# A change to a kernel

A Trainium2 kernel in Tile. Each change is traced through the code before it is run; then its result is given, and at the end why.

## The inputs

From the reference program:

~~~python
D_MODEL = 1024
BATCH = 1
SEQ = 512
DEPTH = 1
CHUNK = 64
EPS = 1e-6
A_HEADS = 8
A_DK = 128
A_DV = 256
CONV_W = 4
B_HEADS = 4
B_DK = 256
B_DV = 512
ROPE_BASE = 10000.0
D_FF = 4 * D_MODEL
A_QK = A_HEADS * A_DK
A_V = A_HEADS * A_DV
B_QK = B_HEADS * B_DK
B_V = B_HEADS * B_DV
IN_SIZES = (A_QK, A_QK, A_V, A_V, A_HEADS, A_HEADS, B_QK, B_QK, B_V, B_V, D_MODEL, D_MODEL)
D_IN = sum(IN_SIZES)
kernel_name = "hybrid_gdn_retention_sandwich_block"
_drawn_inputs = setup_inputs
def setup_inputs(seed: int = 0) -> dict:
    key = jax.random.key(seed)
    ks = jax.random.split(key, 16)
    L = DEPTH
    def nrm(k, shape, fan_in):
        return jax.random.normal(k, shape, jnp.float32) * fan_in ** -0.5
    def gain(k, shape):
        return 1.0 + 0.05 * jax.random.normal(k, shape, jnp.float32)
    x = jax.random.normal(ks[0], (BATCH, SEQ, D_MODEL), jnp.float32)
    dt = jnp.exp(jax.random.uniform(ks[8], (L, A_HEADS), jnp.float32,
                                    minval=math.log(1e-3), maxval=math.log(1e-1)))
    dt_bias = dt + jnp.log(-jnp.expm1(-dt))
    a_log = jnp.log(jax.random.uniform(ks[9], (L, A_HEADS), jnp.float32, minval=1.0, maxval=16.0))
    return {
        "x": x,
        "norm_mix_pre": gain(ks[1], (L, D_MODEL)),
        "norm_mix_post": gain(ks[2], (L, D_MODEL)),
        "norm_mlp_pre": gain(ks[3], (L, D_MODEL)),
        "norm_mlp_post": gain(ks[4], (L, D_MODEL)),
        "w_in": nrm(ks[5], (L, D_MODEL, D_IN), D_MODEL),
        "conv_a": nrm(ks[6], (L, CONV_W, 2 * A_QK + A_V), CONV_W),
        "a_log": a_log,
        "dt_bias": dt_bias,
        "norm_a": gain(ks[7], (L, A_DV)),
        "norm_b": gain(ks[10], (L, B_V)),
        "w_br_a": nrm(ks[11], (L, A_V, D_MODEL), A_V),
        "w_br_b": nrm(ks[12], (L, B_V, D_MODEL), B_V),
        "w_out": nrm(ks[13], (L, D_MODEL, D_MODEL), D_MODEL),
        "w_up": nrm(ks[14], (L, D_MODEL, D_FF), D_MODEL),
        "w_down": nrm(ks[15], (L, D_FF, D_MODEL), D_FF),
    }
def setup_inputs(seed=0):
    import zlib
    import numpy as np
    out = dict(_drawn_inputs(seed))
    spreads = {}
    factors = {}
    for name, (base, spread) in spreads.items():
        noise = np.random.default_rng([zlib.crc32(name.encode()), seed]).standard_normal(out[name].shape)
        drawn = base * np.exp(spread * noise) if base else spread * noise
        out[name] = __import__('jax').numpy.asarray(drawn.astype(out[name].dtype))
    for name, factor in factors.items():
        out[name] = (out[name] * factor).astype(out[name].dtype)
    return out
~~~

## The kernel

This version passes the check below. Parts that the changes do not touch are left out, as marked.

~~~python
import itertools
from contextlib import ExitStack
import numpy as np
import concourse.bass as bass
import concourse.tile as tile
from concourse import mybir
from concourse._compat import with_exitstack
F32 = mybir.dt.float32
F32R = mybir.dt.float32r
I32 = mybir.dt.int32
BF16 = mybir.dt.bfloat16
AF = mybir.ActivationFunctionType
ALU = mybir.AluOpType
PSUM = bass.MemoryType.PSUM
DRAM = bass.MemoryType.DRAM
P = 128
T = 512
D = 1024
# ... lines 19 to 22 left out
OFF_GA, OFF_GBR = 12304, 13328
# ... lines 24 to 26 left out
def shape_constants():
# ... lines 28 to 36 left out
    same = (s // 64) == (t // 64)
    past = (s // 64) < (t // 64)
    dist = np.where(same, np.abs(t - s), t - s).astype(np.float64)
    dec = []
# ... lines 41 to 43 left out
    decay = np.stack(dec).astype(np.float32)
# ... lines 45 to 50 left out
def hybrid_block_kernel(ctx: ExitStack, tc: tile.TileContext, a: dict, out: bass.AP):
    nc = tc.nc
    x_d = a["x"][0]
    w_in = a["w_in"][0]
    w_br = [a["w_br_a"][0], a["w_br_b"][0]]
    w_out, w_up, w_down = a["w_out"][0], a["w_up"][0], a["w_down"][0]
    cp = ctx.enter_context(tc.tile_pool(name="cp", bufs=1))
    ring = ctx.enter_context(tc.tile_pool(name="ring", bufs=3))
# ... lines 59 to 65 stand in the diff
    sm = ctx.enter_context(tc.tile_pool(name="sm", bufs=2))
    psm = ctx.enter_context(tc.tile_pool(name="psm", bufs=4, space=PSUM))
    psx = ctx.enter_context(tc.tile_pool(name="psx", bufs=4, space=PSUM))
    dr = ctx.enter_context(tc.tile_pool(name="dr", bufs=2, space=DRAM))
    def mm3(ps, lhs, rhs, first, last):
        lh, ll = lhs
        rh, rl = rhs
        nc.tensor.matmul(ps, lh, rh, start=first, stop=False)
        nc.tensor.matmul(ps, lh, rl, start=False, stop=False)
        nc.tensor.matmul(ps, ll, rh, start=False, stop=last)
    def weights(src, k0, nk, c0, ncols, keep=None, paced=True):
        n = nk * ncols
        i = next(loads)
        pool, tag = raw_pools[i % len(raw_pools)]
        raw = pool.tile([P, 1024], F32, tag=tag, name="raw", bufs=2)
        load = nc.sync.dma_start(
            raw[:, :n].rearrange("p (k c) -> p k c", k=nk),
            src[k0 * P : (k0 + nk) * P, c0 : c0 + ncols].rearrange("(k p) c -> p k c", p=P),
        )
        if paced and i >= 13 and len(trickle) > later_copies[0]:
            copy_block(load)
        with ExitStack() as behind:
            for mark in marks if i < 9 else ():
                behind.enter_context(tc.issue_after(mark.ins))
            return split_weights(raw, n, nk, keep, ahead[0] if i >= 6 else 0)
    def copy_block(load):
        sums, part, k = trickle.pop(0)
        with tc.issue_after(load.ins):
            sums.copy(part, k)
    def split_weights(raw, n, nk, keep=None, ahead=200):
        if keep is None:
            hi = ring.tile([P, 1024], F32R, tag="whi", name="whi")
# ... lines 98 to 107 left out
    class BlockSums:
        def __init__(self, src, c1, c2, tag):
            def block(kh, c):
                return src[4 * kh * P : 4 * (kh + 1) * P, c : c + 512].rearrange("(k p) c -> p k c", p=P)
            self.w12, self.first = block(0, c2), [block(0, c1), block(0, c1), block(1, c2), block(1, c1)]
            self.t = [dr.tile([P, 4, 512], F32, tag=f"{tag}{i}", name="sums", bufs=1) for i in range(4)]
            trickle.extend((self, i, k) for i in (2, 1, 3, 0) for k in (0, 2))
        def copy(self, i, k):
            nc.sync.dma_start(self.t[i][:, k : k + 2, :], self.first[i][:, k : k + 2, :])
        def adds(self):
            for i, k in ((2, 0), (1, 0), (3, 0), (2, 2), (1, 2), (3, 2), (0, 0), (0, 2)):
                src = (self.w12, self.t[2], self.w12, self.t[1])[i]
                yield self.t[i][:, k : k + 2, :], src[:, k : k + 2, :]
        def weights(self, i, ks):
            return block_weights(self.t[i - 1][:, 2 * ks : 2 * ks + 2, :])
    def block_weights(block):
        n = next(loads)
        pool, tag = raw_pools[n % len(raw_pools)]
# ... lines 126 to 142 stand in the diff
        nc.vector.tensor_tensor(a22, a21, a22, ALU.subtract)
# ... lines 144 to 150 stand in the diff
    def bank(pool):
        if pool is psx:
            return [psx.tile([P, T], F32, tag="dl", name="dl", bufs=3) for _ in range(2)]
        return [psm.tile([P, T], F32, tag="mm", name="mm") for _ in range(2)]
    def block_products(src, sums, product):
# ... lines 156 to 162 left out
    def seven(src, c1, c2, sums, product, temp, out):
# ... lines 164 to 208 left out
    def feature_major(src, xs, c0, ncols, kts, krow0=0):
        nf = ncols // P
        pss = [psm.tile([P, xs[0].shape[2]], F32, tag="mm", name="mm") for _ in range(nf)]
        step = 1024 // ncols
        for k0 in range(0, kts, step):
            wh, wl = weights(src, krow0 + k0, step, c0, ncols)
            for f in range(nf):
                fs = slice(f * P, (f + 1) * P)
                for kk in range(step):
                    kt = k0 + kk
                    mm3(
                        pss[f],
                        (wh[:, kk, fs], wl[:, kk, fs]),
                        (xs[0][:, kt, :], xs[1][:, kt, :]),
                        kt == 0,
                        kt == kts - 1,
                    )
        return pss
    def token_major(src, lhs, c0, kts, krow0=0):
        pss = [psm.tile([P, T], F32, tag="mm", name="mm") for _ in range(4)]
        for k0 in range(0, kts, 2):
            wh, wl = weights(src, krow0 + k0, 2, c0, 512)
            for t in range(4):
                tt = slice(t * P, (t + 1) * P)
                for kk in range(2):
                    kt = k0 + kk
                    mm3(
                        pss[t],
                        [x[:, tt] for x in lhs(kt)],
                        (wh[:, kk, :], wl[:, kk, :]),
                        kt == 0,
                        kt == kts - 1,
                    )
        return pss
# ... lines 243 to 250 left out
        for _ in range(3):
# ... lines 252 to 256 left out
        nc.scalar.activation(hi, ps, AF.Copy, scale=scale)
# ... lines 258 to 265 left out
    def transpose(ps, src):
        nc.tensor.transpose(ps, src, ident)
    xs = [act.tile([P, 8, T], F32R, tag="actT", name="actT") for _ in range(2)]
# ... lines 269 to 283 left out
    def rows_to_features(xn, t, dst):
        tt = slice(t * P, (t + 1) * P)
        for half in range(2):
            ps = psx.tile([P, 4, P], F32, tag="dl", name="tr", bufs=3)
            for kk in range(4):
                k = half * 4 + kk
                transpose(ps[:, kk, :], xn[:, k * P : (k + 1) * P])
# ... lines 291 to 305 stand in the diff
        nc.vector.memset(ones, 1.0)
        first = xp.tile([1, 1], F32, name="first", bufs=1)
# ... lines 308 to 311 left out
        pw = psm.tile([P, T], F32, tag="mm", name="warm")
# ... lines 313 to 315 left out
        k_acc = cp.tile([P, 4, D], F32R, tag="acc", name="keep")
        kept = [(k_acc[:, 2 * i, :], k_acc[:, 2 * i + 1, :]) for i in range(2)]
        for _ in range(2):
            w = act.tile([P, 2, D], F32R, tag="og", name="keep")
            kept.append((w[:, 0, :], w[:, 1, :]))
        xts, raws = [], []
        for pair in range(2):
# ... lines 323 to 337 left out
        pv = psx.tile([P, 4, P], F32, tag="dl", name="tr", bufs=3)
# ... lines 339 to 359 left out
            return [psx.tile([P, 2, 256], F32, tag="dl", name="tr", bufs=3) for _ in range(n)]
        def to_features(t, xn, pss, transpose=transpose, ks=range(8)):
            for k in ks:
                transpose(pss[k % 4][:, k // 4, t % 2 * P : t % 2 * P + P], xn[:, k * P : (k + 1) * P])
        def features(pair, k, pss, pin):
            tt = slice(256 * pair, 256 * pair + 256)
            ps, w = pss[k % 4][:, k // 4, :], wf[:, k : k + 1]
            pin(nc.scalar.activation(xs[0][:, k, tt], ps, AF.Copy, scale=w))
            pin(nc.vector.scalar_tensor_tensor(xs[1][:, k, tt], ps, w, xs[0][:, k, tt], ALU.mult, ALU.subtract))
# ... lines 369 to 384 left out
        pss = banks(3) + [psx.tile([P, 2, 256], F32, tag="tr", name="tr", bufs=1)]
# ... lines 386 to 393 left out
        first_keys = [psm.tile([P, T], F32, tag="mm", name="mm") for _ in range(4)]
# ... lines 395 to 424 left out
        pss = banks(3)
# ... lines 426 to 432 left out
        raw = ring.tile([P, 1024], F32, tag="raw", name="raw", bufs=2).rearrange("p (k c) -> p k c", k=8)
        nc.sync.dma_start(raw, w_in[:, OFF_BA : OFF_BA + P].rearrange("(k p) c -> p k c", p=P))
        next(loads)
        ba_w = ring.tile([P, 1024], F32R, tag="whi", name="whi").rearrange("p (k c) -> p k c", k=8)
# ... lines 437 to 459 left out
        pba = psx.tile([P, T], F32, tag="tr", name="pba", bufs=1)
        order = (0, 4, 1, 5, 2, 6, 3, 7)
# ... lines 462 to 472 left out
        pv = psx.tile([P, 4, P], F32, tag="dl", name="tr", bufs=3)
# ... lines 474 to 477 left out
    pa2 = delta_rule.enter_context(tc.tile_pool(name="pa2", bufs=1))
    class Clock:
        def __init__(self):
            self.now = self.vec = self.tr = 0.0
            self.events = {}
            self.chains = []
        def matmul(self, *args, **kwargs):
            m = tc.keep_in_program_order(nc.tensor.matmul(*args, **kwargs))
            n = args[2].free_size() if hasattr(args[2], "free_size") else int(np.prod(args[2].shape[1:]))
            if args[1].dtype == F32R:
                self.now += 0.0135 + n / 2400
            else:
                self.now += 0.006 + 4 * n / 2400
            return m
        def transpose(self, ps, src, by=None):
            tc.keep_in_program_order(nc.tensor.transpose(ps, src, ident if by is None else by))
            self.now += 0.109
        def vector(self, us, after=0.0):
            self.vec = max(self.vec, self.now + after) + us
            return self.vec - self.now
        def bank(self):
            while self.tr > self.now:
                yield self.tr - self.now
        def done(self, name, after=0.0):
            self.events[name] = self.now + after
        def start(self, chain, after=0.0):
            self.chains.append([self.now + after, chain])
        def ready(self, wait):
            if isinstance(wait, str):
# ... lines 507 to 542 left out
    clock = Clock()
    def product_features(src, xs, c0, ncols, kts, krow0, finish):
        nf = ncols // P
        pss = [psm.tile([P, T], F32, tag="mm", name="mm") for _ in range(nf)]
# ... lines 547 to 564 left out
    def product_tokens(src, c0, kts, finish):
        pss = [psm.tile([P, T], F32, tag="mm", name="mm") for _ in range(4)]
        for k0 in range(0, kts, 2):
            clock.vector(1.2)
            wh, wl = weights(src, k0, 2, c0, 512)
            for t in range(4):
                tt = slice(t * P, (t + 1) * P)
                for kk in range(2):
                    kt = k0 + kk
# ... lines 574 to 578 left out
                if k0 + 2 == kts:
                    finish(t, pss[t])
                yield
    def token_bank():
        return psx.tile([P, 4, P], F32, tag="tr", name="tr", bufs=1)
    def chain_bank():
        return psx.tile([P, 4, P], F32, tag="dl", name="dl", bufs=3)
    scratch = pa2.tile([P, T + 16], F32, tag="vn", name="scratch")
# ... lines 587 to 593 stand in the diff
            nc.scalar.copy(baT[:, i * 256 : i * 256 + 256], pba[0:32, i * 256 : i * 256 + 256])
        yield 1.5
        pb = chain_bank()
# ... lines 597 to 631 left out
        sums, totals = (pg[:, i, 0:32].rearrange("p (h c) -> p h c", c=4) for i in range(2))
# ... lines 633 to 658 left out
    def gated_features(o_t, norms, tb=None):
        og = [act.tile([P, 4, T], F32R, tag="og", name="og") for _ in range(2)]
        for f in range(4):
            ps = psx.tile([P, 4, P], F32, tag="tr", name="tr", bufs=1)
            for t in range(4):
                transpose(ps[:, t, :], o_t.feature(t, f))
            split_from(ps.rearrange("p t c -> p (t c)"), og[0][:, f, :], og[1][:, f, :], norms(f))
# ... lines 666 to 672 stand in the diff
        def __call__(self, t):
            return self.rows(t)
    def conv_silu(ps, ch, y, th=None):
        def tap(j):
            return convw[:, j * 32 + ch : j * 32 + ch + 1]
        with tc.high_priority(CONV_PRIO):
            nc.scalar.activation(y, ps, AF.Copy, scale=tap(3))
# ... lines 680 to 688 left out
    def to_tokens(src, bank=token_bank):
        pt = bank()
        for c in range(4):
            clock.transpose(pt[:, c, :], src[:, c * P : (c + 1) * P])
        return pt
    def sum_squares(pt, dst):
        for c in range(4):
# ... lines 696 to 718 stand in the diff
        mt = acc_tile = None
        ssks = [pa2.tile([P, 16], F32, name=f"ssk{g4}") for g4 in range(2)]
        def key_tile(h, ps, th=None):
            conv_silu(ps, 8 + h, kf[:, h, :], th)
            yield clock.vector(2.7, 0.9) + CONV_US + 0.6
            pt = to_tokens(kf[:, h, :], chain_bank)
            with tc.high_priority(KEY_PRIO):
# ... lines 726 to 728 left out
        def keys_chain(g4):
# ... lines 730 to 733 left out
            ns = slice(16 * g4, 16 * g4 + 16)
# ... lines 735 to 748 left out
                pk = psx.tile([P, 4, P], F32, tag="dl", name="dl", bufs=3)
# ... lines 750 to 761 left out
        def base_inverse():
            yield "mt0"
            mrb = act.tile([P, 2, 1024], F32, tag="og", name="mrb")
# ... lines 765 to 770 left out
            rn = act.tile([P, 32, 64], F32, tag="og", name="rn")
# ... lines 772 to 774 left out
            with tc.high_priority(INV_PRIO):
# ... lines 776 to 783 left out
                for j in range(31):
# ... lines 785 to 796 left out
                    for p in parts:
                        r = rb3[:, j + 1 + p.start : j + 1 + p.stop, 0:ni]
                        nc.vector.tensor_tensor(r, r, t3[:, p], ALU.subtract)
                nc.vector.transpose(rn[:, :, 0:32].rearrange("p n c -> p c n"), rb3.rearrange("p c i -> p i c"))
                nc.scalar.copy(rn[blocks[1], :, 32:64], rn[blocks[1], :, 0:32])
# ... lines 802 to 808 stand in the diff
            ys = [y.rearrange("p (n c) -> p n c", n=8) for h in (1, 0) for y in (rn_all[1][:, h, 0:512], rn_all[1][:, h, 512:1024])]
            pairs = [(slice(b, b + 32), slice(b + 32, b + 64)) for b in (0, 64)]
            def bank(w):
                ps = psx.tile([P, T], F32, tag="dl", name="dl", bufs=3)
                return ps[:, : 8 * w].rearrange("p (n c) -> p n c", n=8)
            for (m0, ns, rn), y in zip(groups, ys):
                p1 = bank(32)
# ... lines 816 to 852 left out
        vts, qfs, rqs, rows_of, ogs, zzs = {}, {}, {}, {}, {}, {}
# ... lines 854 to 872 left out
            qf = qfs[g2] = pa2.tile([P, 2, T], F32, tag="qf", name="qf", bufs=3)
# ... lines 874 to 883 left out
                pk = psx.tile([P, 4, P], F32, tag="dl", name="dl", bufs=3)
# ... lines 885 to 898 left out
                def finish(f, ps):
                    clock.start(value_chain(g2, f, ps))
# ... lines 901 to 908 left out
                def finish(f, ps):
                    pss[f] = ps
                    if f == 1:
                        clock.start(query_chain(g2, pss))
# ... lines 913 to 917 left out
                def finish(t, ps):
                    with tc.issue_after(exps[-1].ins):
                        nc.scalar.activation(zz[:, t, :], ps, AF.Silu)
# ... lines 921 to 998 left out
        def gate_chain(g2):
            yield f"z{g2}"
            if g2:
                yield f"ya{g2 - 1}"
            vt, zz, rstd = vts[g2], zzs[g2], rows_of[g2]
            for hh in range(2):
                for t in range(4):
                    ap = vt[:, 2 * hh : 2 * hh + 2, t, :]
                    nc.vector.scalar_tensor_tensor(
# ... lines 1008 to 1015 stand in the diff
            for f in range(4):
                yield from clock.bank()
# ... lines 1018 to 1020 left out
                clock.tr = clock.now + TR_US
                hi, lo = og[0][:, f, :], og[1][:, f, :]
                scale = na[:, f % 2 : f % 2 + 1]
                nc.scalar.activation(hi, ps.rearrange("p t c -> p (t c)"), AF.Copy, scale=scale)
                ya_marks.append(
                    nc.vector.scalar_tensor_tensor(
                        lo, ps.rearrange("p t c -> p (t c)"), scale, hi, ALU.mult, ALU.subtract
                    )
# ... lines 1029 to 1034 stand in the diff
            for g2 in range(4):
                for f in range(4):
                    yield f"v{g2}{f}"
# ... lines 1038 to 1043 stand in the diff
                for j in (1, 3):
                    second_half(f, (j,))
# ... lines 1046 to 1048 left out
        def second_keys_filler():
            ths = act.tile([P, 4, T], F32, tag="og", name="th")
            def finish(f, ps):
                clock.start(key_tile(4 + f, ps, ths[:, f, :]))
            for half in range(2):
                yield from product_features(
                    w_in, xs, OFF_KA + 512 + half * 256, 256, 8, 0, lambda f, ps: finish(2 * half + f, ps)
# ... lines 1056 to 1058 left out
        for step in first_keys_filler():
            while any(clock.ready(c[0]) <= clock.now for c in clock.chains):
# ... lines 1061 to 1066 stand in the diff
        clock.start(delta_chain())
        clock.run(
# ... lines 1069 to 1087 left out
        prev = ogs[3]
        ahead[0] = 200
    with tc.tile_pool(name="pb", bufs=1) as pb_:
        rope = pb_.tile([P, 2, T], F32, name="rope")
# ... lines 1092 to 1105 stand in the diff
                    row = 2 * th + t
                    if ch:
                        nc.vector.tensor_tensor(g[:, row, :], ps[t], u[t], op)
                        out2(row)
                    elif u is None:
                        out1(row, ps[t])
                    else:
                        nc.vector.tensor_tensor(u[t], ps[t], u[t], op)
                        out1(row, u[t])
            seven(w_in, c1, c2, sums, token_product(quarters), tmp, out)
        def rotary(pss, dst):
# ... lines 1117 to 1122 left out
            nc.vector.tensor_tensor(r[0], r[0], r[1], ALU.subtract)
            nc.vector.tensor_tensor(r[2], r[2], r[3], ALU.add)
            for i in range(2):
                nc.scalar.copy(dst[0][:, i, :], r[2 * i])
                nc.vector.tensor_tensor(dst[1][:, i, :], r[2 * i], dst[0][:, i, :], ALU.subtract)
# ... lines 1128 to 1135 stand in the diff
            qs, ks = [qs[:, 0], qs[:, 1]], [ks[:, 0], ks[:, 1]]
            rotary(pss, qs)
            rotary(feature_major(w_in, xs, OFF_KB + h * 256, 256, 8), ks)
            if h == 0:
                ya_marks.append(ya_partial(3, prev))
# ... lines 1141 to 1144 left out
                ps = psx.tile([P, T], F32, tag="dl", name="dl", bufs=3)
# ... lines 1146 to 1161 left out
        def features(h, rows):
            return gated_features(rows, lambda f: nb[:, 4 * h + f : 4 * h + f + 1])
        def outputs(h, scs):
            vs = [pb_.tile([P, 4, T], F32R, tag=f"vr{i}", name="vr") for i in range(2)]
            gs = pb_.tile([P, 4, T], F32, tag="kr", name="gs")
# ... lines 1167 to 1172 left out
            o = pb_.tile([P, 4, T], F32, tag="qr", name="o")
            ss = pb_.tile([P, 4], F32, tag="oss", name="oss")
            for j in range(4):
                ps = psx.tile([P, T], F32, tag="dl", name="dl", bufs=3)
# ... lines 1177 to 1186 left out
                nc.scalar.activation(tmp("osq"), ps, AF.Square, accum_out=ss[:, j : j + 1])
            v = pb_.tile([P, 4], F32, tag="ov", name="ov")
            nc.vector.tensor_scalar(v, ss, 1.0 / 512, EPS, ALU.mult, ALU.add)
            rstd = rsqrt(v, 4, "b")
            for t in range(4):
                nc.vector.scalar_tensor_tensor(
# ... lines 1193 to 1255 stand in the diff
            w = pm.tile([P, D], F32, tag=tag, name=tag)
            rows_in.append(nc.gpsimd.dma_start(w, vec.partition_broadcast(P)))
            return w
        wpost = broadcast_row(a["norm_mix_post"][0], "post")
# ... lines 1260 to 1268 stand in the diff
                    hs = slice(half * 512, half * 512 + 512)
                    mm3(pss[i][half], lhs(kt, tiles[i]), (wh[:, 0, hs], wl[:, 0, hs]), kt == 0, kt == 7)
                if len(tiles) == 2:
                    for kt in range(8):
                        if kt == 6 and len(raw_pools) == 1:
                            raw_pools.append((pm, "raw"))
                        kept[kt] = weights(src, krow0 + kt, 1, 0, D, keeps(kt))
# ... lines 1276 to 1310 left out
            return [halves(act.tile([P, 4, T], F32R, tag="og", name="keep")) for _ in range(2)]
        def four_keeps(pool, tag):
            w = pool.tile([P, 4, D], F32R, tag=tag, name="keep")
# ... lines 1314 to 1316 left out
        def mix_done(t, ps):
            xn = add_normed(t, ps, wpost)
            y = norm_halves([(x2[:, t, hs], lambda half: None) for hs in hss])
            for half in range(2):
                hs = hss[half]
                nc.vector.scalar_tensor_tensor(xn[:, hs], x2[:, t, hs], y, wmlp[:, hs], ALU.mult, ALU.mult)
            rows_to_features(xn, t, hn)
        keeps = [None] * 3 + og_keeps() + s4_keep() + four_keeps(pm, "r4")
        row_tiles(
            w_out,
            lambda kt, t: [m[:, kt, t * P : (t + 1) * P] for m in mix],
# ... lines 1328 to 1333 stand in the diff
                nc.vector.tensor_tensor(r, ps, u, op)
                ps = r
            nc.scalar.activation(r, ps, AF.Relu)
            nc.scalar.activation(r, r, AF.Square)
            return split(r, dst) if dst else None
# ... lines 1339 to 1346 stand in the diff
                og = [act.tile([P, 2, 4, 256], F32R, tag="og", name="ffq") for _ in range(2)]
                a2 = act.tile([P, 2, 2, 4, 256], F32R, tag="actT", name="ffq")
                self.a2 = a2
                self.dst = {
                    "11": [og[0][:, 0], og[0][:, 1]],
                    "12": [a2[:, 0, 0], a2[:, 1, 0]],
                    "22": [a2[:, 0, 1], a2[:, 1, 1]],
                }
                self.last = grp == 3
                if self.last:
                    self.dst["21"] = [og[1][:, 0], og[1][:, 1]]
                else:
                    s23 = act.tile([P, 2, 2, 4, 256], F32R, tag="actT", name="ffq")
                    s4 = pm.tile([P, 2, 4, 256], F32R, tag="s4", name="ffq")
                    for i, s in enumerate((og[1], s23[:, 0], s23[:, 1], s4)):
                        self.dst[f"s{i + 1}"] = [s[:, 0], s[:, 1]]
            def fs(self, name, f):
                return [w[:, f : f + 2, :] for w in self.dst[name]]
            def take(self, kh, f, ps, th=None):
# ... lines 1366 to 1372 left out
                else:
                    square_relu(ps.rearrange("p (h t) -> p h t", h=2), r, None)
                    for th in range(2):
                        name = f"{th + 1}1"
                        if name in self.dst:
                            split(r[:, th], [w[:, f, :] for w in self.dst[name]])
            def first_sums(self, f):
                fs = slice(f, f + 2)
                r11, r21, r22 = self.r[:, 0, 0, fs, :], self.r[:, 0, 1, fs, :], self.r[:, 1, 1, fs, :]
# ... lines 1382 to 1388 stand in the diff
                nc.vector.tensor_tensor(self.r[:, 1, 0], self.r[:, 1, 0], self.r[:, 0, 0], ALU.add)
                split(self.r[:, 1, 0], self.dst["s4"])
        def seven_down(grp, x):
            src = w_down[grp * D : (grp + 1) * D, :]
            plain, summed = block_products(src, down_sums[grp], token_product(x))
            p1, u2 = ([pm.tile([P, T], F32, tag="u", name=n, bufs=4) for _ in range(2)] for n in ("p1", "u2"))
            def add(th, ch, parts, op=ALU.add, new=False):
                with tc.high_priority(400 if new else 0):
                    for t in range(2):
                        dst = facc[:, 2 * th + t, hss[ch]]
# ... lines 1399 to 1424 left out
            add(1, 1, p1, ALU.subtract)
# ... lines 1426 to 1428 left out
            add(0, 1, u2, ALU.subtract)
        facc = pm.tile([P, 4, D], F32, tag="facc", name="facc")
# ... lines 1431 to 1437 stand in the diff
                        with tc.high_priority(150 * half):
# ... lines 1439 to 1444 stand in the diff
                seven_down(grp, sq.dst)
            else:
                wk = four_keeps(act, "actT") + s4_keep()
                for i in range(2):
                    h = pm.tile([P, 8, T], F32R, tag=f"hn{i}", name="keep").rearrange("p k t -> p (k t)")
                    wk += [(h[:, j * 1024 : j * 1024 + 1024], h[:, j * 1024 + 1024 : j * 1024 + 2048]) for j in (0, 2)]
                wk += four_keeps(pm, "r4")[:1]
                def ff_tile(kt, t):
                    tt = slice((t % 2) * P, (t % 2 + 1) * P)
                    return [w[:, kt % 4, tt] for w in sq.dst[f"{t // 2 + 1}{kt // 4 + 1}"]]
                def ff_done(t, ps):
                    parts = [facc[:, t, hs] for hs in hss]
                    for half in range(2):
                        nc.vector.tensor_tensor(parts[half], parts[half], ps[half], ALU.add)
                    add_normed(t, parts, wpost)
# ... lines 1460 to 1466 stand in the diff
]
def kernel(**inputs):
    import concourse.bacc as _bacc
    from concourse.bass_utils import run_bass_kernel_spmd as _run
# ... lines 1471 to 1484 left out
~~~

## The check

Each version is built for the chip and then run in the instruction-level simulator with its race detector on. The run must end, and the outputs must be finite and agree with the reference within bounds. A version can fail by a data race, a semaphore race, a deadlock, NaN or inf, wrong values, a read of memory that it has not written, or a refusal by the build. The simulator fills memory that was never written with NaN and refuses most reads of bytes that still belong to an earlier tile. Tile gives a tile its slot at its first write; tiles of one tag take their slots in the order in which the code first writes them, while other ready work may be reordered; a deadlock over slots is found when the kernel is built.

## Change 1, to the kernel above

~~~diff
--- before.py
+++ after.py
@@ -59,7 +59,7 @@
     raw_pools = [(ring, "raw")]
     loads = itertools.count()
     trickle = []
-    later_copies = [24]
+    later_copies = [32]
     ahead = [200]
     marks = []
     act = ctx.enter_context(tc.tile_pool(name="act", bufs=2))
@@ -126,17 +126,19 @@
         raw = pool.tile([P, 1024], F32, tag=tag, name="raw", bufs=2)
         nc.sync.dma_start(raw.rearrange("p (k c) -> p k c", k=2), block)
         return split_weights(raw, 1024, 2)
+    ga_sums = BlockSums(w_in, OFF_GA, OFF_GA + 512, "ga")
     vg_sums = [BlockSums(w_in, OFF_VB + h * 512, OFF_GB + h * 512, f"vg{h}") for h in range(4)]
+    gb_sums = BlockSums(w_in, OFF_GBR, OFF_GBR + 512, "gb")
     down_sums = [BlockSums(w_down[grp * D : (grp + 1) * D, :], 0, 512, f"dn{grp}") for grp in range(3)]
-    adds = itertools.chain.from_iterable(sums.adds() for sums in vg_sums + down_sums)
+    adds = itertools.chain.from_iterable(sums.adds() for sums in [ga_sums] + vg_sums + [gb_sums] + down_sums)
     def add_blocks(mark, n):
         with tc.issue_after(mark.ins):
             for dst, src in itertools.islice(adds, n):
                 tc.keep_in_program_order(nc.gpsimd.dma_start(dst, src, accum_op=ALU.add))
     def quarter(xs, kh, th):
         return [x[:, 4 * kh : 4 * kh + 4, 256 * th : 256 * th + 256] for x in xs]
-    def sum_quarters(xs, full, sums, quarters):
-        a11, a12, a21, a22 = full
+    def sum_quarters(xs, full, form, quarters):
+        (a22, a11), a21, a12 = full
         for a, (kh, th) in ((a21, (0, 1)), (a22, (1, 1)), (a11, (0, 0)), (a12, (1, 0))):
             h, l = quarter(xs, kh, th)
             nc.vector.tensor_tensor(a, h, l, ALU.add)
@@ -144,7 +146,8 @@
         nc.vector.tensor_tensor(a21, a11, a21, ALU.subtract)
         nc.vector.tensor_tensor(a11, a22, a11, ALU.subtract)
         nc.vector.tensor_tensor(a12, a12, a11, ALU.add)
-        for i, (a, s) in enumerate(zip((a22, a11, a21, a12), sums)):
+        for i, a in enumerate((a22, a11, a21, a12)):
+            s = form(i)
             nc.scalar.copy(s[:, 0], a)
             nc.vector.tensor_tensor(s[:, 1], a, s[:, 0], ALU.subtract)
             quarters[f"s{i + 1}"] = [s[:, 0], s[:, 1]]
@@ -291,15 +294,32 @@
             ks = slice(half * 4, half * 4 + 4)
             nc.scalar.copy(dst[0][:, ks, tt], ps)
             nc.vector.tensor_tensor(dst[1][:, ks, tt], ps, dst[0][:, ks, tt], ALU.subtract)
+    forms = ExitStack()
+    pf = forms.enter_context(tc.tile_pool(name="pf", bufs=1))
+    class Halves:
+        def __init__(self, n, tiles):
+            self.n, self.tiles = n, tiles
+        def __getitem__(self, key):
+            p, n, *rest = key
+            i = (n.start if isinstance(n, slice) else n) // self.n
+            o = i * self.n
+            n = slice(n.start - o, n.stop - o) if isinstance(n, slice) else n - o
+            return self.tiles[i][(p, n, *rest)]
+    def two_halves(pool, name, tag, n, width):
+        return Halves(n, [
+            pf.tile([P, n, width], F32, tag=tag, name=name),
+            pool.tile([P, n, width], F32, name=name),
+        ])
     delta_rule = ExitStack()
     pa = delta_rule.enter_context(tc.tile_pool(name="pa", bufs=1))
-    kf = pa.tile([P, 8, T], F32, name="kf")
-    kd = pa.tile([P, 32, P], F32, name="kd")
-    rt = pa.tile([P, 32, P], F32, name="rt")
+    kf = two_halves(pa, "kf", "f0", 4, T)
+    kd = two_halves(pa, "kd", "f1", 16, P)
+    rt = two_halves(pa, "rt", "f2", 16, P)
     rinv = pa.tile([P, 32], F32, name="rinv")
     br = pa.tile([P, 32], F32, name="br")
     brd = pa.tile([P, 32], F32, name="brd")
-    nc.gpsimd.memset(rt, 0.0)
+    for i in range(2):
+        nc.gpsimd.memset(rt.tiles[i], 0.0)
     with tc.tile_pool(name="xp", bufs=2) as xp:
         warm = xp.tile([P, T], BF16, name="warm", bufs=1)
         nc.vector.memset(warm, 0.0)
@@ -587,7 +607,7 @@
     g_d = dr.tile([32, P], F32, tag="g", name="g_d", bufs=1)
     exps = []
     pool_marks = []
-    dall = pa2.tile([P, 32, P], F32, name="dall")
+    dall = two_halves(pa2, "dall", "f3", 16, P)
     def small_chain():
         baT = pa2.tile([32, T], F32, tag="st", name="baT")
         for i in range(2):
@@ -666,7 +686,7 @@
         return og
     def branch_partial(w, og, krow0):
         for half in range(2):
-            yield half, feature_major(w, og, half * 512, 512, 4, krow0)
+            yield half, token_major(w, lambda kt: [o[:, kt, :] for o in og], half * 512, 4, krow0)
     class Rows:
         def __init__(self, rows, feature):
             self.rows, self.feature = rows, feature
@@ -696,23 +716,58 @@
             junk = sm.tile([P, 480], BF16, tag="junk", name="junk", bufs=1)[:, :P]
             nc.scalar.activation(junk, pt[:, c, :], AF.Square, accum_out=dst[:, c : c + 1])
     ya_marks = []
+    quarters = {"11": quarter(xs, 0, 0), "12": quarter(xs, 1, 0), "22": quarter(xs, 1, 1)}
+    def acc_rows(t, half):
+        return acc_t[:, t, half * 512 : half * 512 + 512]
     def ya_partial(g2, og):
-        for half, pss in branch_partial(w_br[0], og, 4 * g2):
-            for f in range(4):
-                dst = acc[:, half * 4 + f, :]
-                with tc.high_priority(300):
-                    added = nc.vector.tensor_tensor(dst, dst, pss[f], ALU.add)
+        for half in range(2):
+            ws = []
+            for pair in range(2):
+                pss = bank((psx, psm)[pair])
+                for j in range(2):
+                    if not pair:
+                        ws.append(weights(w_br[0], 4 * g2 + 2 * j, 2, half * 512, 512))
+                    wh, wl = ws[j]
+                    for i in range(2):
+                        tt = slice((2 * pair + i) * P, (2 * pair + i + 1) * P)
+                        for kk in range(2):
+                            kt = 2 * j + kk
+                            mm3(
+                                pss[i], [o[:, kt, tt] for o in og], (wh[:, kk, :], wl[:, kk, :]), kt == 0, kt == 3
+                            )
+                for i in range(2):
+                    dst = acc_rows(2 * pair + i, half)
+                    with tc.high_priority(300):
+                        added = nc.vector.tensor_tensor(dst, dst, pss[i], ALU.add)
         return added
     def ya_filler(g2):
         def make():
-            for quarter in range(4):
-                def finish(f, ps, quarter=quarter):
-                    dst = acc[:, quarter * 2 + f, :]
-                    if g2 == 0:
-                        nc.scalar.copy(dst, ps)
-                    else:
-                        nc.vector.tensor_tensor(dst, dst, ps, ALU.add)
-                yield from product_features(w_br[0], ogs[g2], quarter * 256, 256, 4, 4 * g2, finish)
+            og = ogs[g2]
+            for half in range(2):
+                ws = []
+                for pair in range(2):
+                    pss = [psm.tile([P, T], F32, tag="mm", name="mm") for _ in range(2)]
+                    for j in range(2):
+                        if not pair:
+                            clock.vector(1.2)
+                            ws.append(weights(w_br[0], 4 * g2 + 2 * j, 2, half * 512, 512))
+                        for i in range(2):
+                            t = 2 * pair + i
+                            tt = slice(t * P, (t + 1) * P)
+                            for kk in range(2):
+                                kt = 2 * j + kk
+                                for q in range(3):
+                                    clock.matmul(
+                                        pss[i], og[q // 2][:, kt, tt], ws[j][q % 2][:, kk, :],
+                                        start=kt + q == 0, stop=kt == 3 and q == 2,
+                                    )
+                            if j:
+                                dst = acc_rows(t, half)
+                                if g2 == 0:
+                                    nc.scalar.copy(dst, pss[i])
+                                else:
+                                    nc.vector.tensor_tensor(dst, dst, pss[i], ALU.add)
+                            yield
             clock.done(f"ya{g2}")
         return make
     with delta_rule:
@@ -802,7 +857,9 @@
                 wide = mb.rearrange("p (n c) -> p n c", c=32)
                 nc.vector.transpose(wide.rearrange("p n c -> p c n"), rb3)
                 for b in (1, 3, 0, 2):
-                    nc.scalar.copy(rt[blocks[b], :, blocks[b]], wide[blocks[b]])
+                    for i in range(2):
+                        ns = slice(16 * i, 16 * i + 16)
+                        nc.scalar.copy(rt[blocks[b], ns, blocks[b]], wide[blocks[b], ns])
             clock.done("inverse", INV_US)
         def double_blocks():
             groups = [(m0, slice(m0, m0 + 8), rn_all[0][:, m0 : m0 + 8, :]) for m0 in (0, 8, 16, 24)]
@@ -1008,8 +1065,8 @@
                         ap, ap, rstd[:, hh * 4 + t : hh * 4 + t + 1], zz[:, t, hh * 256 : hh * 256 + 256].rearrange("p (a n) -> p a n", a=2),
                         ALU.mult, ALU.mult,
                     )
-            if g2 in (1, 2):
-                add_blocks(ya_marks[-1], 8 + 2 * g2)
+            if g2:
+                add_blocks(ya_marks[-1], (0, 14, 14, 12)[g2])
             clock.done(f"gate{g2}")
             yield GATE_US
             og = ogs[g2] = [act.tile([P, 4, T], F32R, tag="og", name="og") for _ in range(2)]
@@ -1029,6 +1086,14 @@
                 )
                 yield FEAT_US
             clock.done(f"og{g2}")
+        def feature_sums():
+            x = pf.tile([P, 2, 4, 256], F32, tag="f3", name="full")
+            y = pf.tile([P, 2, 4, 256], F32, tag="f2", name="full")
+            z = pa2.tile([P, 2, T], F32, tag="qf", name="full", bufs=3)
+            def form(i):
+                return pf.tile([P, 2, 4, 256], F32R, tag=f"f{(0, 1, 3, 2)[i]}", name="xsum")
+            full = (x[:, 0], x[:, 1]), y[:, 0], z.rearrange("p a (k t) -> p (a k) t", k=2)
+            sum_quarters(xs, full, form, quarters)
         def delta_chain():
             yield "inverse"
             yield from double_blocks()
@@ -1038,6 +1103,8 @@
                 yield f"q{g2}"
                 yield from recurrence(g2)
                 clock.start(gate_chain(g2))
+                if g2 == 1:
+                    feature_sums()
         def first_keys_filler():
             ths = pa2.tile([P, 4, T], F32, tag="zz", name="th")
             for f in range(4):
@@ -1061,6 +1128,7 @@
                 clock.step(next(c for c in clock.chains if clock.ready(c[0]) <= clock.now))
         acc = cp.tile([P, 8, T], F32, tag="acc", name="acc")
         mt = acc.rearrange("p k t -> p (k t)").rearrange("p (n c) -> p n c", c=P)
+        acc_t = acc.rearrange("p k t -> p (k t)").rearrange("p (t d) -> p t d", t=4)
         clock.start(keys_chain(0))
         clock.start(keys_chain(1))
         clock.start(base_inverse())
@@ -1092,14 +1160,9 @@
         nc.gpsimd.dma_start(rope, a["c_rope"])
         cos, sin = rope[:, 0, :], rope[:, 1, :]
         accb = acc
-        ya_d = dr.tile([P, 8, T], F32, tag="ya", name="ya_d", bufs=1)
+        ya_d = dr.tile([P, 4, D], F32, tag="ya", name="ya_d", bufs=1)
         def tmp(name):
             return pb_.tile([P, T], F32, tag="tm", name=name, bufs=8)
-        quarters = {"11": quarter(xs, 0, 0), "12": quarter(xs, 1, 0), "22": quarter(xs, 1, 1)}
-        def feature_sums():
-            full = [pb_.tile([P, 2, 4, 256], F32, tag=f"vr{i}", name="full") for i in range(2)]
-            sums = [pb_.tile([P, 2, 4, 256], F32R, tag=f"xs{i}", name="xsum") for i in range(4)]
-            sum_quarters(xs, [f[:, i] for f in full for i in range(2)], sums, quarters)
         def values_and_gates(sums, c1, c2, g, out1, out2):
             def out(th, ch, ps, u=None, op=None):
                 for t in range(2):
@@ -1128,8 +1191,8 @@
         def scores(h, rows):
             dec = pb_.tile([P, T], F32, tag="dec", name="dec")
             decay = nc.gpsimd.dma_start(dec, a["c_decay"][h])
-            if h:
-                add_blocks(decay, (8, 2, 4)[h - 1])
+            if h > 1:
+                add_blocks(decay, 8)
             pss = feature_major(w_in, xs, OFF_QB + h * 256, 256, 8)
             og = features(h - 1, rows) if rows else None
             qs, ks = (pb_.tile([P, 2, 2, T], F32R, tag=nm, name=nm) for nm in ("qr", "kr"))
@@ -1193,63 +1256,84 @@
                     o[:, t, :], o[:, t, :], rstd[:, t : t + 1], gs[:, t, :], ALU.mult, ALU.mult
                 )
             return Rows(None, lambda t, f: o[:, t, f * P : (f + 1) * P])
-        def gate_product(off, half):
-            return feature_major(w_in, xs, off + half * 512, 512, 8)
+        def gate_unit(sums, off, gated):
+            def out(th, ch, ps, u=None, op=None):
+                for t in range(2):
+                    src = ps[t]
+                    if u is not None:
+                        src = tmp("g_s") if th and ch else u[t]
+                        with tc.high_priority(400):
+                            nc.vector.tensor_tensor(src, ps[t], u[t], op)
+                    gated(2 * th + t, ch, src)
+            seven(w_in, off, off + 512, sums, token_product(quarters), tmp, out)
         rows = None
         for h in range(4):
             scs, og = scores(h, rows)
             if h == 0:
-                with tc.issue_after(ya_marks[-1].ins):
-                    feature_sums()
-                for half in range(2):
-                    pss = gate_product(OFF_GA, half)
-                    for f in range(4):
-                        ta = tmp("g_t")
-                        nc.scalar.activation(ta, pss[f], AF.Tanh, scale=0.5)
-                        dst = acc[:, half * 4 + f, :]
-                        nc.vector.scalar_tensor_tensor(dst, ta, 1.0, dst, ALU.add, ALU.mult)
-                    nc.gpsimd.dma_start(ya_d[:, half * 4 : half * 4 + 4, :], acc[:, half * 4 : half * 4 + 4, :])
+                def gate_a(t, half, src):
+                    ta = tmp("g_t")
+                    nc.scalar.activation(ta, src, AF.Tanh, scale=0.5)
+                    dst = acc_rows(t, half)
+                    nc.vector.scalar_tensor_tensor(dst, ta, 1.0, dst, ALU.add, ALU.mult)
+                gate_unit(ga_sums, OFF_GA, gate_a)
+                for t in range(4):
+                    nc.gpsimd.dma_start(ya_d[:, t, :], acc_t[:, t, :])
             else:
                 for half, pss in branch_partial(w_br[1], og, 4 * (h - 1)):
-                    for f in range(4):
-                        dst = accb[:, half * 4 + f, :]
+                    for t in range(4):
+                        dst = acc_rows(t, half)
                         if h == 1:
-                            nc.scalar.copy(dst, pss[f])
+                            nc.scalar.copy(dst, pss[t])
                         else:
-                            nc.vector.tensor_tensor(dst, dst, pss[f], ALU.add)
+                            nc.vector.tensor_tensor(dst, dst, pss[t], ALU.add)
             if h == 0:
                 raw_pools.append((pb_, "ych"))
-                later_copies[0] = 0
+                later_copies[0] = 16
             rows = outputs(h, scs)
-        gates = []
-        ya = []
-        for half in range(2):
-            ya.append(pb_.tile([P, 4, T], F32, tag=f"xs{2 + half}", name="ya"))
-            kept = nc.gpsimd.dma_start(ya[half], ya_d[:, half * 4 : half * 4 + 4, :])
-        add_blocks(kept, 10)
-        for half in range(2):
-            pss = gate_product(OFF_GBR, half)
-            if half == 0:
-                og = features(3, rows)
-            tbt = pb_.tile([P, 4, T], F32, tag=f"xs{half}", name="tb")
-            for f in range(4):
-                nc.scalar.activation(tbt[:, f, :], pss[f], AF.Tanh, scale=0.5)
-            gates.append(tbt)
-            for f in range(4):
-                ft = half * 4 + f
-                m = accb[:, ft, :]
-                nc.vector.scalar_tensor_tensor(m, tbt[:, f, :], 1.0, m, ALU.add, ALU.mult)
-                nc.vector.tensor_tensor(m, m, ya[half][:, f, :], ALU.add)
+        og = features(3, rows)
+        ya, gates = [], []
+        for i in range(2):
+            ya.append(pb_.tile([P, 2, D], F32, tag=f"vr{i}", name="ya"))
+            kept = nc.gpsimd.dma_start(ya[i], ya_d[:, 2 * i : 2 * i + 2, :])
+            gates.append(pb_.tile([P, 2, D], F32, tag=("qr", "kr")[i], name="tb"))
+        def gate_b(t, half, src):
+            hs = slice(half * 512, half * 512 + 512)
+            tb = gates[t // 2][:, t % 2, hs]
+            nc.scalar.activation(tb, src, AF.Tanh, scale=0.5)
+            m = acc_rows(t, half)
+            nc.vector.scalar_tensor_tensor(m, tb, 1.0, m, ALU.add, ALU.mult)
+            nc.vector.tensor_tensor(m, m, ya[t // 2][:, t % 2, hs], ALU.add)
+        gate_unit(gb_sums, OFF_GBR, gate_b)
+        kept = []
+        for i in (1, 0, 3, 2):
+            keep = None
+            if i != 2:
+                w = pf.tile([P, 2, D], F32R, tag=f"f{i}", name="keep")
+                keep = w[:, 0, :], w[:, 1, :]
+            kept.append(weights(w_br[1], 12 + len(kept), 1, 0, D, keep))
         mix = [act.tile([P, 8, T], F32R, tag="actT", name="actT") for _ in range(2)]
-        for half, pss in branch_partial(w_br[1], og, 12):
-            for f in range(4):
-                ft = half * 4 + f
-                m = gates[half][:, f, :]
-                nc.vector.scalar_tensor_tensor(m, m, 1.0, pss[f], ALU.add, ALU.mult)
-                nc.vector.tensor_tensor(m, m, accb[:, ft, :], ALU.add)
-                nc.scalar.activation(mix[0][:, ft, :], m, AF.Copy, scale=0.5)
-                nc.vector.scalar_tensor_tensor(mix[1][:, ft, :], m, 0.5, mix[0][:, ft, :], ALU.mult, ALU.subtract)
+        for pair in (1, 0):
+            pss = [[psm.tile([P, T], F32, tag="mm", name="mm") for _ in range(2)] for _ in range(2)]
+            for i in range(2):
+                t = 2 * pair + i
+                tt = slice(t * P, (t + 1) * P)
+                for half in range(2):
+                    hs = slice(half * 512, half * 512 + 512)
+                    for kt in range(4):
+                        mm3(
+                            pss[i][half], [o[:, kt, tt] for o in og], [w[:, 0, hs] for w in kept[kt]], kt == 0, kt == 3
+                        )
+                    m = gates[pair][:, i, hs]
+                    nc.vector.scalar_tensor_tensor(m, m, 1.0, pss[i][half], ALU.add, ALU.mult)
+                    nc.vector.tensor_tensor(m, m, acc_rows(t, half), ALU.add)
+                    ps = psx.tile([P, 4, P], F32, tag="dl", name="tr", bufs=3)
+                    for f in range(4):
+                        transpose(ps[:, f, :], m[:, f * P : (f + 1) * P])
+                    fs = slice(half * 4, half * 4 + 4)
+                    nc.scalar.activation(mix[0][:, fs, tt], ps, AF.Copy, scale=0.5)
+                    nc.vector.scalar_tensor_tensor(mix[1][:, fs, tt], ps, 0.5, mix[0][:, fs, tt], ALU.mult, ALU.subtract)
         raw_pools.pop()
+    forms.close()
     with tc.tile_pool(name="pm", bufs=1) as pm:
         rows_in = []
         def broadcast_row(vec, tag):
@@ -1260,9 +1344,9 @@
         wmlp = broadcast_row(a["norm_mlp_pre"][0], "wmlp")
         x2 = acc.rearrange("p k t -> p (k t)").rearrange("p (t d) -> p t d", t=4)
         hn = [pm.tile([P, 8, T], F32R, tag=f"hn{i}", name="hn") for i in range(2)]
-        def row_tiles(src, lhs, krow0, keeps, done):
+        def row_tiles(src, lhs, krow0, keeps, done, order):
             kept = {}
-            for tiles in ((0, 1), (2,), (3,)):
+            for tiles in order:
                 pss = [[psm.tile([P, T], F32, tag="mm", name="mm") for _ in range(2)] for _ in tiles]
                 def product(i, half, kt):
                     wh, wl = kept[kt]
@@ -1328,6 +1412,7 @@
             0,
             lambda kt: keeps[kt],
             mix_done,
+            ((2, 3), (0,), (1,)),
         )
         def square_relu(ps, r, dst, u=None, op=None):
             if u is not None:
@@ -1339,8 +1424,7 @@
         def split(r, dst):
             return nc.scalar.copy(dst[0], r), nc.vector.tensor_tensor(dst[1], r, dst[0], ALU.subtract)
         wpost = broadcast_row(a["norm_mlp_post"][0], "post")
-        with tc.issue_after(rows_in[1].ins):
-            add_blocks(residual, 10)
+        later_copies[0] = 8
         class Squares:
             def __init__(self, grp):
                 self.r = pm.tile([P, 2, 2, 4, 256], F32, tag="r4", name="r4")
@@ -1382,7 +1466,7 @@
                 nc.vector.tensor_tensor(r22, r21, r22, ALU.subtract)
                 nc.vector.tensor_tensor(r21, r11, r21, ALU.subtract)
                 nc.vector.tensor_tensor(r11, r22, r11, ALU.subtract)
-                split(r11, self.fs("s2", f))
+                self.sums_mark = split(r11, self.fs("s2", f))[0]
             def other_sums(self):
                 split(self.r[:, 1, 1], self.dst["s1"])
                 split(self.r[:, 0, 1], self.dst["s3"])
@@ -1431,7 +1515,7 @@
         for grp in range(4):
             sq = Squares(grp)
             for half in range(2):
-                for th in (None,) if grp or half else (0, 1):
+                for th in (None,) if grp or half else (1, 0):
                     tt = slice(0, T) if th is None else slice(256 * th, 256 * th + 256)
                     pss = feature_major(w_up, [h[:, :, tt] for h in hn], grp * 1024 + half * 512, 512, 8)
                     for f in range(4):
@@ -1439,6 +1523,9 @@
                             sq.take(half, f, pss[f], th)
                             if half and f % 2 and not sq.last:
                                 sq.first_sums(f - 1)
+            if grp < 2:
+                later_copies[0] = 0
+                add_blocks(sq.sums_mark, 8)
             if not sq.last:
                 sq.other_sums()
             if grp < 3:
@@ -1460,7 +1547,7 @@
                     for half in range(2):
                         eng = nc.scalar if half else nc.sync
                         eng.dma_start(out[0, t * P : (t + 1) * P, hss[half]], x2[:, t, hss[half]])
-                row_tiles(w_down, ff_tile, grp * 8, lambda kt: wk[kt], ff_done)
+                row_tiles(w_down, ff_tile, grp * 8, lambda kt: wk[kt], ff_done, ((0, 1), (2,), (3,)))
 _INS = [
     "x", "norm_mix_pre", "norm_mix_post", "norm_mlp_pre", "norm_mlp_post", "w_in", "conv_a", "a_log",
     "dt_bias", "norm_a", "norm_b", "w_br_a", "w_br_b", "w_out", "w_up", "w_down",
~~~

### Trace

1. Hunks in order.
- `later_copies` goes from 24 to 32.
- `ga_sums` and `gb_sums` join the DRAM block sums. `sum_quarters` takes `form(i)` and a regrouped `full`.
- `pf` is a new pool with tags f0..f3. `Halves` splits `kf`, `kd`, `rt` and `dall` between `pf` and `pa`/`pa2`.
- `branch_partial`, `ya_partial` and `ya_filler` become token-major into `acc_t`.
- `rt` is written in halves, and the `add_blocks` counts change.
- `feature_sums` moves into `delta_chain`, reusing f0..f3 and `qf`.
- The gates use `seven`. The last branch product uses kept weights and transposes.
- `row_tiles` takes an order, the th order flips, and the last adds follow `sums_mark`.

2. Do copies and adds balance? There are nine `BlockSums` (ga, four vg, gb, three dn), so 72 copies and 72 adds. The adds come as 14+14+12 = 40 at gates 1..3, 8+8 at h=2,3, and 8+8 at grp 0,1, total 72. The first 40 are ga plus vg, then gb, dn0, dn1, dn2. Each set is added before its `seven`: gb before the last gate, dn0 before grp 0, dn1 in grp 0, dn2 in grp 1.

3. Does each copy precede its add in the code? An accumulate into an uncopied DRAM tile would read NaN.
- A load covers 128x1024 weights. Gate 1 waits for z1 and ya0, so at least k 8, ba 1, v 8, q 4, z 8 and ya 4 = 33 loads are issued. Those with `i >= 13` number 20.
- Fourteen adds are ga's eight and vg0's first six. The sixth is (3,2), whose copy is vg0's sixth, so 14 copies are needed.
- Gate 2 has at least 47 loads, 34 eligible. Its adds reach (2,2) of vg2, the third being (3,0), so 29 copies are needed.
- Gate 3 has 61 loads, 48 eligible, and 40 copies are allowed by `> later_copies[0]` with 72-32. All 40 are done.

This rests on those loads keeping the default `paced=True`; some callers are left out.

4. Later copies. After h=0 the threshold is 16. Scores and branch of h=1 give 2+2+4 = 8 loads even without the ones inside `outputs`, so gb's eight are ready at h=2, and dn0's eight likewise at h=3. With threshold 8, grp 0's `w_up` issues 8+4 loads, so dn1 is copied before `add_blocks(sq.sums_mark, 8)`. Threshold 0 then allows grp 1's eight loads to copy dn2. `sums_mark` is set by `first_sums`, which runs for every group but the last, so the name exists at grp 0 and 1.

5. `Halves` indexing: could a slice cross a half? The printed uses are `kf[:, h, :]`, 16-wide `ns`, and the edited `rt[blocks[b], ns, blocks[b]]` with 0:16 and 16:32. Groups of eight at 0, 8, 16, 24 would each fit a half. The accesses in `recurrence` and `small_chain` are left out, and no unsliced use is printed. The memset covers both `rt.tiles`.

6. `feature_sums` after `recurrence(1)`: does it take bytes still wanted? Half 0 holds n 0..15. The rearrangement `"p (h c) -> p h c"` with c=4 makes that heads 0..3, the heads of g2 0 and 1, whose recurrence is already in the code. Double blocks came earlier by `yield from double_blocks()`. The release waits on all accessors, so a late PE read orders the vector write. No printed access to a first half follows.

7. Order of slots inside `feature_sums`. `x` takes f3 (a22, a11), `y` f2 (a21), and `z` a `qf` slot (a12).
- Trip 0 reads a22 and writes f0; trip 1 reads a11 and writes f1.
- Trip 2 reads a21 in f2 and writes f3, where x had its last read in trip 1.
- Trip 3 reads a12 in `z` and writes f2, where y had its last read in trip 2.

No tile waits on its own reader. For `qf`, three slots serve q0..q3 and z; q0 and q1 have all readers traced by then. The subtraction order is unchanged by name, since `(a22, a11), a21, a12 = full` binds the same four results. The new z view merges a (stride 512) and k (stride 256) into four rows of 256.

8. Space. The delta phase held 4x16 = 64 KiB in these tiles and now holds pf 32 + pa 24 + pa2 8 = 64. In pb, the removed four `xs{i}` tags were 4x8 KiB, replaced by pf's 32. Only the `xp` phase grows, by f3's 8 KiB, against a total that cannot be formed. `pf` opens before `pa` and closes after `pb_`, so nesting holds.

9. `ya_filler`, by hand: half 0, pair 0, j=0 loads rows 4g2 and 4g2+1. For kt=0, q=0 start is set; q 0,1,2 gives hi*hi, hi*lo, lo*hi; stop is at kt=3, q=2. With `if j`, the bank is drained once kt reaches 3. Pair 1 reuses `ws[0]` and `ws[1]`, two of three `whi` slots; the next half's second weight waits for `ws[0]`, whose readers are already traced. `ya_partial` uses two `dl` and two `mm` banks, one 2 KiB bank each.

10. Layout. `acc_rows(t, half)` is tokens by 512 features, and `token_major` yields the same. `gate_unit` sends row 2*th+t and column half ch, with `OFF_GA + 512` as second column block; 12304+1024 = 13328 matches `OFF_GBR`. Gate A's result goes to `ya_d[:, t, :]` and returns as `ya[t // 2][:, t % 2, hs]`, the same place.

11. Is a partial sum overwritten in place too early? `u[t]` was already overwritten for ch=0. The new case is (0,1); (1,1) is spared by `tmp("g_s")`. In `seven_down` the printed order puts `add(0, 1, u2, ...)` last. The lines of `seven` itself are left out, so nothing printed contradicts the reuse. Tag "tm" has eight slots, and g_s and g_t are short-lived.

12. Last product. `12 + len(kept)` is evaluated before the append: 12, 13, 14, 15. f1, f0, f3 held s2, s1, s3, whose readers in gate B's `seven` are earlier; the fourth goes to `whi`. `m` becomes (tb+1)*branch + acc with one PSUM operand, which the Trainium skill's PSUM page permits for VectorE. Four 128-wide transposes fill one bank, copied to `mix[..][:, fs, tt]` with the 0.5. That equals the old formula transposed.

13. Tags vr, qr and kr are 8 KiB and free once `features(3, rows)` has read `o`. `row_tiles` begins with tiles (2, 3), so the two-tile branch still loads `kept` first. `mix_done` takes t, and th order (1, 0) matches tokens 256..511 being ready first.

14. Weighing: copy counts, slot turnover and layouts close on printed lines. The riskiest new access is the reuse of f3/f2 by `form`, closed by `(0, 1, 3, 2)[i]` and the call after `recurrence(1)`. Remaining doubt lies in unseen `Halves` accesses, in `seven`, and in xp's space. The forecast is a pass.

Verdict before the run: it passes the check (chance of passing: 79 in 100).

### Result

The version passed the check. It also gave the right result on a Trainium2 chip.

## Why change 1 passed

A near version deadlocked:

~~~text
DeadlockException: Deadlock detected!
Tile xsum_2845 (needed by I-2846, InstTensorCopy from kernel.py::151) is waiting for a slot of tag 'f2' of pool 'pf' (bufs=1); all of that tag's slots are held by full_2826.
Tile dec_6129 (needed by I-6130, InstDMACopy from kernel.py::1193) is waiting for a slot of tag 'dec' (without tag= or offset=, a tile's tag is its name) of pool 'pb' (bufs=1); all of that tag's slots are held by dec_5388.
Tile raw_5212 (needed by I-5213, InstDMACopy from kernel.py::127) is waiting for a slot of tag 'raw' (without tag= or offset=, a tile's tag is its name) of pool 'ring' (bufs=2); all of that tag's slots are held by raw_5134, raw_5176.
[cut]
~~~

From that version to this one (the hunks that bear on the fault; 8 others are left out):

~~~diff
--- before.py
+++ after.py
@@ -1093,5 +1093,5 @@
             def form(i):
                 return pf.tile([P, 2, 4, 256], F32R, tag=f"f{(0, 1, 3, 2)[i]}", name="xsum")
-            full = (x[:, 0], x[:, 1]), z.rearrange("p a (k t) -> p (a k) t", k=2), y[:, 0]
+            full = (x[:, 0], x[:, 1]), y[:, 0], z.rearrange("p a (k t) -> p (a k) t", k=2)
             sum_quarters(xs, full, form, quarters)
         def delta_chain():
~~~

The easiest place to break was slot reuse inside `feature_sums`: two of the four `xsum` results are written into tags (`f3` and `f2`) whose single slots hold inputs of the same loop. The last loop trip of `sum_quarters` reads `a12` and asks for `form(3)`, which `(0, 1, 3, 2)[i]` maps to `f2`. With `full = (x[:, 0], x[:, 1]), y[:, 0], z.rearrange(...)`, `a12` lies in `z` (tag `qf`). The `f2` tile `y` holds `a21`, last read in trip 2, so the slot comes free. Likewise `x` in `f3` is finished after trip 1, before trip 2 asks for `f3`.

The near version bound `z` to `a21` and `y[:, 0]` to `a12`. Its trip 3 needed `f2` for the result of a copy that reads the `full` tile occupying `f2`. The copy cannot start before its slot, and the slot cannot be released before the copy. The message names this: `xsum_2845`, needed by I-2846 (a TensorCopy), waits for `f2` of pool `pf` held by `full_2826`. The waits of `dec` and `raw` likely follow from it.

The rule comes from the stated check, slots given at first write, and from the message.

The trace in hindsight. Step 7 decided it: it walked all four trips and put `a12` in `z` while `y` "had its last read in trip 2", which is the property the near version lacks. Its tag order f0, f1, f3, f2 recounts correctly, as do the 72 copies and adds, the 14, 29 and 40 copies needed, and the 64 KiB before and after. Steps 3, 5, 6, 8 and 11 leaned on left-out lines: callers of `weights` that could set `paced`, `Halves` accesses, `recurrence`, the `xp` total and `seven`. The pass settles these for the simulator and the build; the right result on the chip was reported separately.

To carry over. When a change writes results into single-slot tags that also hold the inputs, list for each trip which tile is read and which tag is requested. The requested tag's present holder must not be read by the instruction that asks for the slot, nor by one that depends on it.
